# A change to a kernel

A Trainium2 kernel in Tile for eight cores. Each change is traced through the code before it is run; then its result is given, and at the end why.

## The inputs

From the reference program:

~~~python
D_MODEL = 2048
BATCH = 1
SEQ = 256
DEPTH = 1
HEAD_DIM = 128
N_HEADS_A = 8
N_HEADS_B = 8
D_A = N_HEADS_A * HEAD_DIM
D_B = N_HEADS_B * HEAD_DIM
D_MIX = D_A + D_B
IDX_HEADS = 16
IDX_DIM = 64
DSA_TOPK_MAX = 256
MOBA_BLOCK = 256
MOBA_TOPK_MAX = 3
DSA_Q_CHUNK = 64
MOBA_Q_CHUNK = 16
RMS_EPS = 1e-6
NEG_INF = -1e30
COL_WIDTHS = [D_A, D_A, D_A, D_A,
              IDX_HEADS * IDX_DIM, IDX_DIM, IDX_HEADS,
              D_B, D_B, D_B, D_B]
D_IN = sum(COL_WIDTHS)
COL_SPLITS = [int(s) for s in np.cumsum(COL_WIDTHS)[:-1]]
kernel_name = "hybrid_dsa_moba_adaln_block"
_drawn_inputs = setup_float32
def setup_float32(seed: int = 0) -> dict:
    key = jax.random.key(0)
    ks = jax.random.split(key, 12)
    nrm = jax.random.normal
    x = nrm(ks[0], (BATCH, SEQ, D_MODEL), jnp.float32)
    c = nrm(ks[1], (BATCH, D_MODEL), jnp.float32)
    w_ada = nrm(ks[2], (DEPTH, D_MODEL, 3 * D_MODEL), jnp.float32) * (0.5 * D_MODEL ** -0.5)
    b_ada = 0.01 * nrm(ks[3], (DEPTH, 3 * D_MODEL), jnp.float32)
    g_norm = 1.0 + 0.02 * nrm(ks[4], (DEPTH, D_MODEL), jnp.float32)
    w_in = nrm(ks[5], (DEPTH, D_MODEL, D_IN), jnp.float32) * D_MODEL ** -0.5
    q_norm_a = 1.0 + 0.02 * nrm(ks[6], (DEPTH, HEAD_DIM), jnp.float32)
    k_norm_a = 1.0 + 0.02 * nrm(ks[7], (DEPTH, HEAD_DIM), jnp.float32)
    k_norm_idx = 1.0 + 0.02 * nrm(ks[8], (DEPTH, IDX_DIM), jnp.float32)
    q_norm_b = 1.0 + 0.02 * nrm(ks[9], (DEPTH, HEAD_DIM), jnp.float32)
    k_norm_b = 1.0 + 0.02 * nrm(ks[10], (DEPTH, HEAD_DIM), jnp.float32)
    w_out = nrm(ks[11], (DEPTH, D_MIX, D_MODEL), jnp.float32) * D_MIX ** -0.5
    return {"x": x, "c": c, "w_ada": w_ada, "b_ada": b_ada, "g_norm": g_norm, "w_in": w_in,
            "q_norm_a": q_norm_a, "k_norm_a": k_norm_a, "k_norm_idx": k_norm_idx,
            "q_norm_b": q_norm_b, "k_norm_b": k_norm_b, "w_out": w_out}
def setup_float32(seed=0):
    import zlib
    import numpy as np
    out = dict(_drawn_inputs(seed))
    spreads = {}
    factors = {'b_ada': 7.178,
     'g_norm': 5.366,
     'q_norm_a': 8.0,
     'k_norm_a': 8.0,
     'k_norm_idx': 7.349,
     'q_norm_b': 8.0,
     'k_norm_b': 8.0}
    for name, (base, spread) in spreads.items():
        noise = np.random.default_rng([zlib.crc32(name.encode()), seed]).standard_normal(out[name].shape)
        drawn = base * np.exp(spread * noise) if base else spread * noise
        out[name] = __import__('jax').numpy.asarray(drawn.astype(out[name].dtype))
    for name, factor in factors.items():
        out[name] = (out[name] * factor).astype(out[name].dtype)
    return out
def setup_inputs():
    return {k: jnp.asarray(v).astype(jnp.bfloat16) for k, v in setup_float32(0).items()}
~~~

## The kernel

This version passes the check below.

~~~python
from concourse import mybir
import concourse.bass as bass
import numpy as np
BF = mybir.dt.bfloat16
F32 = mybir.dt.float32
F16 = mybir.dt.float16
AF = mybir.ActivationFunctionType
OP = mybir.AluOpType
AX = mybir.AxisListType
ALL = [list(range(8))]
M8 = ("core_a", "core_b", "hbm")
NEG = -1e30
def input_shard_spec():
    return {
        "x": (None, None, M8),
        "g_norm": (None, M8),
        "w_out": (None, None, M8),
    }
def _tables():
    h = np.arange(16)
    pc = np.zeros((8, 128, 12), np.float32)
    causal = np.zeros((8, 64, 128), np.float32)
    for j in range(8):
        pc[j, :, 0] = -(2.0 ** -(2 * (j % 4) + 1))
        pc[j, :, 1] = -(2.0 ** -(2 * (j % 4) + 2))
        pc[j, :, 2] = float(j < 4)
        pc[j, :, 3] = float(j >= 4)
        pc[j, 64 + h, 4 + (h // 2) % 4] = 1.0
        pc[j, 64 + h, 8 + (h // 8) * 2 + h % 2] = 1.0
        for u in range(2):
            for t in range(2):
                for i in range(16):
                    row = 128 * t + 16 * j + i
                    key = 128 * u + np.arange(128)
                    causal[j, 32 * u + 16 * t + i] = np.where(key <= row, 0.0, NEG)
    return pc, causal
def kernel(tc, ins, outs):
    nc = tc.nc
    out = outs[0]
    pc_np, causal_np = _tables()
    pc_d = nc.inline_tensor(pc_np, name="pct")
    causal_d = nc.inline_tensor(causal_np.astype(mybir.dt.np(BF)), name="causalt")
    SYNC = mybir.DependencyInfo(mybir.DependencyClass.Sync, mybir.DependencyReason.DATA)
    def after(a, b):
        tc.add_manual_dep(a.ins, b.ins.name, SYNC, reason="dma order")
    pid = nc.sync.partition_id()
    pida = nc.scalar.partition_id()
    w_in = ins["w_in"][0].rearrange("(k p) n -> p k n", p=128)
    w_idx = ins["w_in"][0].rearrange("(k t p) n -> p k t n", p=128, t=2)
    w_ada = ins["w_ada"][0].rearrange("(p k) n -> p k n", p=128)
    b_ada = ins["b_ada"]
    from contextlib import ExitStack
    ET = mybir.EngineType
    with ExitStack() as es:
        es.enter_context(tc.manual_schedule(engines={ET.PE, ET.Activation, ET.DVE, ET.SP}))
        sb = es.enter_context(tc.sbuf_pool(name="sb", bufs=1))
        pp = es.enter_context(tc.psum_pool(name="pp", bufs=8))
        def T(shape, dt, name):
            return sb.tile(shape, dt, name=name)
        def P(shape, dt=F32):
            return pp.tile(shape, dt, name="bank", tag="bank")
        def coll(name, dst, src, **kw):
            with tc.collective(replica_groups=ALL, shared_outs=[dst], sems=1, stream=name) as cc:
                inc = cc.remote_dma_broadcast_einops(dst, src, remote_sem=cc.sems[0], **kw)
                cc.wait_inc(cc.sems[0], inc, acquire=[dst])
        nc.scalar.preload_act_table_set("natural_log_exp_and_others")
        eps = T([128, 4], F32, "eps")
        nc.vector.memset(eps[:, 0:1], 1e-6)
        ones_bf = T([128, 512], BF, "ones_bf")
        nc.vector.memset(ones_bf[:], 1.0)
        ident_t = T([128, 128], F32, "ident")
        ident = ident_t[:]
        nc.vector.memset(ident, 1.0)
        nc.gpsimd.affine_select(out=ident, in_=ident, pattern=[[-1, 128]], compare_op=OP.is_equal, fill=0.0, base=0, channel_multiplier=1)
        ones_g = T([128, 128], F32, "ones_g")
        nc.vector.memset(ones_g[:], 1.0)
        rB = T([128, 128], BF, "rB")
        causal = T([128, 128], BF, "causal")
        ksq = T([128, 32], F32, "ksq")
        wl = T([128, 4, 32], F32, "wl")
        selp = T([128, 2, 128], F32, "selp")
        for z in (rB, causal, ksq, wl, selp):
            nc.vector.memset(z[:], 0.0)
        x_sb = T([128, 2, 256], BF, "x_sb")
        nc.scalar.dma_start(out=x_sb[:], in_=ins["x"][0].rearrange("(t p) n -> p t n", p=128))
        c_sb = T([128, 16], BF, "c_sb")
        nc.scalar.dma_start(out=c_sb[:], in_=ins["c"][0].rearrange("(p k) -> p k", p=128))
        ada = T([128, 2, 16, 256], BF, "ada")
        def load_ada(s, k0, k1):
            return nc.sync.dma_start(out=ada[:, s, k0:k1],
                                     in_=w_ada[:, k0:k1, bass.ds(pid * 256 + 2048 * s, 256)])
        load_ada(0, 0, 8)
        load_ada(0, 8, 12)
        ss = T([128, 2], F32, "ss")
        junk = T([128, 2, 256], F32, "junk")
        nc.scalar.activation(out=junk[:, 0], in_=x_sb[:, 0], func=AF.Square, accum_out=ss[:, 0:1])
        ss_op = nc.vector.scalar_tensor_tensor(out=junk[:, 1], in0=x_sb[:, 1], scalar=1.0, in1=x_sb[:, 1], op0=OP.mult, op1=OP.mult, accum_out=ss[:, 1:2])
        ssa = T([128, 8, 2], F32, "ssa")
        coll("X", ssa[:], ss[:], repeat="R p f -> S p R f")
        after(load_ada(0, 12, 16), ss_op)
        load_ada(1, 0, 8)
        pc = T([128, 12], F32, "pc")
        nc.sync.dma_start(out=pc[:], in_=pc_d[bass.ds(pid, 1)].rearrange("o p f -> p (o f)"))
        rA = T([4, 256], BF, "rA")
        nc.sync.dma_start(out=rA[0:3], in_=b_ada[0].rearrange("(s n) -> s n", s=3)[:, bass.ds(pid * 256, 256)])
        nc.sync.dma_start(out=rA[3:4], in_=ins["g_norm"][:, :])
        load_ada(1, 8, 16)
        widx = T([128, 2, 1104], BF, "widx")
        nc.sync.dma_start(out=widx[:], in_=w_idx[:, bass.ds(pid, 1), :, 4096:5200].rearrange("p o t n -> p (o t) n"))
        w4 = T([128, 4, 16, 256], BF, "w4")
        def load_w4(s, hf, k0=0, k1=8):
            k0, k1 = 8 * hf + k0, 8 * hf + k1
            return nc.sync.dma_start(
                out=w4[:, s, k0:k1],
                in_=w_in[:, k0:k1, bass.ds((pid // 4) * 4176 + pid * 256 + 1024 * s, 256)])
        load_w4(0, 0)
        for i, n in enumerate(["q_norm_a", "k_norm_a", "q_norm_b", "k_norm_b"]):
            nc.sync.dma_start(out=rB[i:i + 1], in_=ins[n][:, :])
        nc.sync.dma_start(out=rB[4:5, 0:64], in_=ins["k_norm_idx"][:, :])
        nc.sync.dma_start(out=causal[0:64], in_=causal_d[bass.ds(pid, 1)].rearrange("o p f -> p (o f)"))
        ident_bf = T([128, 128], BF, "ident_bf")
        nc.vector.tensor_copy(out=ident_bf[:], in_=ident)
        ss = T([128, 2], F32, "ss")
        junk = T([128, 256], F32, "junk")
        warm = P([128, 512])
        def heat(n):
            for _ in range(n):
                nc.tensor.matmul(warm[:], lhsT=ones_bf[:, 0:128], rhs=ones_bf[:], start=True, stop=True)
        dist = T([128, 2, 256], BF, "dist")
        nc.gpsimd.iota(dist[:], pattern=[[128, 2], [-1, 256]], base=0, channel_multiplier=1, allow_small_or_imprecise_dtypes=True)
        nc.gpsimd.affine_select(out=dist[:], in_=dist[:], pattern=[[128, 2], [-1, 256]], compare_op=OP.is_ge, fill=1e32, base=0, channel_multiplier=1)
        ce = T([128, 16], F32, "ce")
        nc.scalar.activation(out=ce[:], in_=c_sb[:], func=AF.Exp, scale=-1.0)
        nc.vector.tensor_scalar(out=ce[:], in0=ce[:], scalar1=1.0, scalar2=None, op0=OP.add)
        nc.vector.reciprocal(out=ce[:], in_=ce[:])
        cs = T([128, 16], F32, "cs")
        nc.vector.tensor_tensor(out=cs[:], in0=ce[:], in1=c_sb[:], op=OP.mult)
        chl = T([128, 16, 2], F16, "chl")
        nc.vector.tensor_copy(out=chl[:, :, 0], in_=cs[:])
        nc.vector.tensor_tensor(out=chl[:, :, 1], in0=cs[:], in1=chl[:, :, 0], op=OP.subtract)
        for u in range(2):
            nc.vector.tensor_reduce(out=selp[:, u, 32 * u:32 * u + 32], in_=ident.rearrange("p (b m) -> p m b", b=4), axis=AX.X, op=OP.add)
        aps = P([128, 2, 2, 2])
        def matvec(s, hf):
            for t in range(2):
                for k in range(8 * hf, 8 * hf + 8):
                    nc.tensor.matmul(aps[:, s, t], lhsT=ada[:, s, k, 128 * t:128 * t + 128], rhs=chl[:, k],
                                     start=(s == 0 and t == 0 and k == 0), stop=(k == 15), skip_group_check=True)
        matvec(0, 0)
        matvec(0, 1)
        sst = T([128, 2], F32, "sst")
        nc.vector.tensor_reduce(out=sst[:], in_=ssa[:].rearrange("p r t -> p t r"), axis=AX.X, op=OP.add)
        rstd = T([128, 2], F32, "rstd")
        nc.scalar.activation(out=rstd[:], in_=sst[:], func=AF.Ln, scale=1.0 / 2048, bias=eps[:, 0:1])
        nc.scalar.activation(out=rstd[:], in_=rstd[:], func=AF.Exp, scale=-0.5)
        xn = T([128, 2, 256], F32, "xn")
        for t in range(2):
            nc.vector.tensor_scalar(out=xn[:, t], in0=x_sb[:, t], scalar1=rstd[:, t:t + 1], scalar2=None, op0=OP.mult)
        xT = [P([128, 256]) for _ in range(2)]
        for t in range(2):
            for r in range(2):
                nc.tensor.transpose(xT[t][:, 128 * r:128 * r + 128], xn[:, r, 128 * t:128 * t + 128], ident)
        matvec(1, 0)
        vps = P([128, 2, 4], BF)
        for t in range(2):
            nc.tensor.transpose(vps[:, t], rA[:, 128 * t:128 * t + 128], ident_bf[0:4, 0:4])
        vec = T([128, 2, 4], F32, "vec")
        nc.vector.tensor_copy(out=vec[:], in_=vps[:])
        nc.vector.tensor_scalar(out=vec[:, :, 1], in0=vec[:, :, 1], scalar1=1.0, scalar2=None, op0=OP.add)
        bg1 = T([128, 2], F32, "bg1")
        nc.vector.tensor_tensor(out=bg1[:], in0=vec[:, :, 1], in1=vec[:, :, 3], op=OP.mult)
        shf = T([128, 2], F32, "shf")
        nc.vector.tensor_reduce(out=shf[:], in_=aps[:, 0], axis=AX.X, op=OP.add)
        nc.vector.tensor_tensor(out=shf[:], in0=shf[:], in1=vec[:, :, 0], op=OP.add)
        heat(2)
        matvec(1, 1)
        heat(3)
        gsc = T([128, 2], F32, "gsc")
        nc.vector.tensor_reduce(out=gsc[:], in_=aps[:, 1], axis=AX.X, op=OP.add)
        for t in range(2):
            nc.vector.tensor_scalar(out=gsc[:, t:t + 1], in0=gsc[:, t:t + 1], scalar1=vec[:, t, 3:4], scalar2=bg1[:, t:t + 1], op0=OP.mult, op1=OP.add)
        hi = T([128, 2, 256], F16, "hi")
        lo = T([128, 2, 256], F16, "lo")
        h32 = T([128, 2, 256], F32, "h32")
        nc.scalar.activation(out=hi[:, 0], in_=xT[0][:], func=AF.Identity, scale=gsc[:, 0:1], bias=shf[:, 0:1])
        nc.vector.tensor_scalar(out=hi[:, 1], in0=xT[1][:], scalar1=gsc[:, 1:2], scalar2=shf[:, 1:2], op0=OP.mult, op1=OP.add)
        nc.scalar.activation(out=h32[:, 0], in_=xT[0][:], func=AF.Identity, scale=gsc[:, 0:1], bias=shf[:, 0:1])
        nc.vector.tensor_scalar(out=h32[:, 1], in0=xT[1][:], scalar1=gsc[:, 1:2], scalar2=shf[:, 1:2], op0=OP.mult, op1=OP.add)
        hT = T([128, 8, 2, 256], F16, "hT")
        coll("H", hT[:].rearrange("p r t n -> p r (t n)"), hi[:].rearrange("p t n -> p (t n)"), repeat="R p f -> S p R f")
        for t in range(2):
            nc.vector.tensor_tensor(out=lo[:, t], in0=h32[:, t], in1=hi[:, t], op=OP.subtract)
        def part(ps, lw, passes=(0, 1)):
            for i in passes:
                for t in range(2):
                    nc.tensor.matmul(ps, lhsT=lw(t), rhs=(hi, lo)[i][:, t], start=(i == 0 and t == 0), stop=(i == 1 and t == 1))
        def spread(eng, dst, ps):
            o = dst.rearrange("p s (t i) -> p t s i", t=2)
            i_ = ps.rearrange("p (t s i) -> p t s i", t=2, s=8)
            if eng == 0:
                return nc.vector.tensor_copy(out=o, in_=i_)
            return nc.scalar.copy(out=o, in_=i_)
        sk = T([80, 8, 32], F32, "sk")
        kps = P([80, 256])
        klw = lambda t: widx[:, t, 1024:1104]
        qps = {(0, b): P([128, 256]) for b in range(2)}
        qlw = lambda g, b: lambda t: widx[:, t, 512 * g + 128 * b:512 * g + 128 * b + 128]
        part(kps[:], klw, (0,))
        for b in range(2):
            part(qps[0, b][:], qlw(0, b), (0,))
        part(kps[:], klw, (1,))
        spread(0, sk[:], kps[:])
        rk = T([80, 8, 32], F32, "rk")
        coll("K", rk[:], sk[:], rearrange="R p S f -> S p R f")
        rq, sqs = [], []
        for g in range(2):
            sqs.append(T([128, 8, 4, 32], F32, f"sq{g}"))
            rq.append(T([128, 8, 4, 32], F32, f"rq{g}"))
        def q_part(g, b):
            if (g, b) in qps:
                part(qps[g, b][:], qlw(g, b), (1,))
            else:
                qps[g, b] = P([128, 256])
                part(qps[g, b][:], qlw(g, b))
            return spread(1 - b % 2, sqs[g][:, :, b], qps[g, b][:])
        def q_send(g):
            coll(f"Q{g}", rq[g][:].rearrange("p r a b -> p r (a b)"), sqs[g][:].rearrange("p s a b -> p s (a b)"), rearrange="R p S f -> S p R f")
        for b in range(4):
            q0_evac = q_part(0, b)
        q_send(0)
        after(load_w4(0, 1, 0, 4), q0_evac)
        for b in range(3):
            q_part(1, b)
        kw = T([80, 32], F32, "kw")
        nc.vector.tensor_reduce(out=kw[:], in_=rk[:].rearrange("p r b -> p b r"), axis=AX.X, op=OP.add)
        nc.vector.tensor_tensor(out=ksq[0:64], in0=kw[0:64], in1=kw[0:64], op=OP.mult)
        nc.vector.tensor_tensor(out=wl[64:80], in0=kw[64:80].unsqueeze(1).broadcast_to([16, 4, 32]), in1=pc[64:80, 4:8].unsqueeze(2).broadcast_to([16, 4, 32]), op=OP.mult)
        q_evac = q_part(1, 3)
        q_send(1)
        def proj(s, ps, k0, k1, hs=(0, 1)):
            for h in hs:
                for k in range(k0, k1):
                    nc.tensor.matmul(ps[:, h], lhsT=w4[:, s, k, 128 * h:128 * h + 128], rhs=hT[:, k // 2, k % 2],
                                     start=(k == 0 and h == 0), stop=(k == 15), skip_group_check=True)
        def squares(s, ps):
            sq = T([128, 2, 256], BF, f"psq{s}")
            nc.scalar.activation(out=sq[:], in_=ps[:], func=AF.Square)
            return sq
        qproj = P([128, 2, 256])
        kproj = P([128, 2, 256])
        proj(0, qproj, 0, 3, (0,))
        kss = P([128, 32])
        nc.tensor.matmul(kss[:], lhsT=ones_g[:], rhs=ksq[:], start=True, stop=True)
        wvp = P([128, 4])
        nc.tensor.matmul(wvp[:], lhsT=wl[:].rearrange("p b r -> p (b r)"), rhs=pc[:, 8:12], start=True, stop=True)
        nps = P([128, 5])
        nc.tensor.matmul(nps[:], lhsT=rB[:], rhs=ident_bf[:, 0:5], start=True, stop=True)
        nv = T([128, 5], F32, "nv")
        nc.vector.tensor_copy(out=nv[:], in_=nps[:])
        gsel = T([128, 2], F32, "gsel")
        nc.vector.tensor_scalar(out=gsel[:], in0=nv[:, 0:2], scalar1=pc[:, 2:3], scalar2=None, op0=OP.mult)
        gsel2 = T([128, 2], F32, "gsel2")
        nc.vector.scalar_tensor_tensor(out=gsel2[:], in0=nv[:, 2:4], scalar=pc[:, 3:4], in1=gsel[:], op0=OP.mult, op1=OP.add)
        gqk = T([128, 1], F32, "gqk")
        nc.vector.scalar_tensor_tensor(out=gqk[:], in0=gsel2[:, 0:1], scalar=128.0 ** -0.5, in1=gsel2[:, 1:2], op0=OP.mult, op1=OP.mult)
        proj(0, qproj, 3, 8, (0,))
        kr = T([64, 32], F32, "kr")
        nc.scalar.activation(out=kr[:], in_=kss[0:64], func=AF.Ln, scale=1.0 / 64, bias=eps[0:64, 0:1])
        nc.scalar.activation(out=kr[:], in_=kr[:], func=AF.Exp, scale=-0.5)
        db = T([128, 2, 3, 128], BF, "db")
        for h in range(2):
            nc.scalar.mul(db[:, h, 0], dist[:, 0, 0:128], pc[:, h:h + 1])
            nc.scalar.mul(db[:, h, 1:3].rearrange("p u f -> p (u f)"), dist[:, 1], pc[:, h:h + 1])
        kn = T([128, 32], F32, "kn")
        nc.vector.scalar_tensor_tensor(out=kn[0:64], in0=kw[0:64], scalar=nv[0:64, 4:5], in1=kr[:], op0=OP.mult, op1=OP.mult)
        kn_op = nc.vector.tensor_copy(out=kn[64:128], in_=kn[0:64])
        kall = T([128, 8, 32], F32, "kall")
        coll("KN", kall[:], kn[:], repeat="R p f -> S p R f")
        wv = T([128, 4], F32, "wv")
        nc.vector.tensor_copy(out=wv[:], in_=wvp[:])
        wo = T([128, 16, 256], BF, "wo")
        w_out = ins["w_out"][0].rearrange("(k p) n -> p k n", p=128)
        after(load_w4(0, 1, 4, 8), kn_op)
        for s, hf in ((1, 0), (1, 1), (3, 0), (3, 1), (2, 0), (2, 1)):
            load_w4(s, hf)
        nc.sync.dma_start(out=wo[:, 0:4], in_=w_out[:, 0:4])
        proj(0, qproj, 0, 8, (1,))
        proj(0, qproj, 8, 12)
        kv = kall[:].rearrange("p r (t i) -> p t r i", t=2)
        score = P([128, 128])
        nc.tensor.matmul(score[:], lhsT=ident_bf[:], rhs=causal[:], start=True, stop=False, skip_group_check=True)
        qTs = []
        for g in range(2):
            qTs.append(T([128, 4, 32], F32, f"qT{g}"))
            nc.vector.tensor_reduce(out=qTs[g][:], in_=rq[g][:].rearrange("p r a b -> p a b r"), axis=AX.X, op=OP.add)
        for g in range(2):
            lgs = [P([128, 256]) for _ in range(2)]
            for e in range(2):
                nc.tensor.matmul(lgs[e][:].rearrange("p (t r i) -> p t r i", t=2, r=8),
                                 lhsT=qTs[g][64 * e:64 * e + 64].rearrange("p b r -> p (b r)"),
                                 rhs=kv[64 * e:64 * e + 64], start=True, stop=True)
            rl = T([128, 256], F32, f"rl{g}")
            nc.scalar.activation(out=rl[:], in_=lgs[0][:], func=AF.Relu)
            a1 = T([128, 256], F32, f"a1{g}")
            a2 = T([128, 256], F32, f"a2{g}")
            if g == 0:
                nc.vector.tensor_scalar(out=a1[:], in0=lgs[1][:], scalar1=0.0, scalar2=wv[:, 1:2], op0=OP.max, op1=OP.mult)
                nc.vector.scalar_tensor_tensor(out=a2[:], in0=rl[:], scalar=wv[:, 0:1], in1=a1[:], op0=OP.mult, op1=OP.add)
                a20 = a2
            else:
                rl1 = T([128, 256], F32, "rl11")
                nc.scalar.activation(out=rl1[:], in_=lgs[1][:], func=AF.Relu)
                nc.vector.scalar_tensor_tensor(out=a1[:], in0=rl[:], scalar=wv[:, 2:3], in1=a20[:], op0=OP.mult, op1=OP.add)
                nc.vector.scalar_tensor_tensor(out=a2[:], in0=rl1[:], scalar=wv[:, 3:4], in1=a1[:], op0=OP.mult, op1=OP.add)
        proj(0, qproj, 12, 16)
        qsq = squares(0, qproj)
        q16 = T([128, 2, 256], F16, "q16")
        nc.scalar.copy(out=q16[:], in_=qproj[:])
        def head_sum(a, last):
            for u in range(2):
                nc.tensor.matmul(score[:], lhsT=selp[:, u], rhs=a[:, 128 * u:128 * u + 128], start=False, stop=(last and u == 1), skip_group_check=True)
        proj(1, kproj, 0, 6, (0,))
        head_sum(a2, True)
        proj(1, kproj, 6, 8, (0,))
        wk = T([64, 128], F32, "wk")
        tk = T([64, 64], F32, "tk")
        for i in range(8):
            src = score if i == 0 else wk
            nc.vector.max(out=tk[:, 8 * i:8 * i + 8], in_=src[0:64])
            if i < 7:
                nc.vector.match_replace(out=wk[:], in_to_replace=tk[:, 8 * i:8 * i + 8], in_values=src[0:64], imm_value=-3e38)
        tks = T([64, 64], F32, "tks")
        nc.vector.tensor_copy(out=tks[0:32], in_=tk[32:64])
        nc.vector.tensor_copy(out=tks[32:64], in_=tk[0:32])
        tm = T([64, 64], F32, "tm")
        nc.vector.tensor_tensor(out=tm[:], in0=tk[:], in1=tks[:, ::-1], op=OP.max)
        th = T([64, 1], F32, "th")
        nc.vector.tensor_reduce(out=th[:], in_=tm[:], axis=AX.X, op=OP.min)
        mk = T([64, 128], BF, "mk")
        mk_op = nc.vector.tensor_scalar(out=mk[:], in0=score[0:64], scalar1=th[:], scalar2=NEG, op0=OP.is_lt, op1=OP.mult)
        ma = T([128, 4, 128], BF, "ma")
        coll("M", ma[:], mk[:], repeat="R (a i) f -> S (R i) a f", sizes={"a": 4})
        after(nc.sync.dma_start(out=wo[:, 4:16], in_=w_out[:, 4:16]), mk_op)
        adag = T([128, 16, 256], BF, "adag")
        for hf in range(2):
            nc.sync.dma_start(out=adag[:, 8 * hf:8 * hf + 8], in_=w_ada[:, 8 * hf:8 * hf + 8, bass.ds(pid * 256 + 4096, 256)])
        proj(1, kproj, 0, 8, (1,))
        rqp = P([128, 2, 2])
        for t in range(2):
            for h in range(2):
                nc.tensor.matmul(rqp[:, t, h:h + 1], lhsT=qsq[:, h, 128 * t:128 * t + 128], rhs=ones_bf[:, 0:1],
                                 start=(t == 0 and h == 0), stop=True, skip_group_check=True)
        rqn = T([128, 2, 2], F32, "rqn")
        nc.scalar.activation(out=rqn[:], in_=rqp[:], func=AF.Ln, scale=1.0 / 128, bias=eps[:, 0:1])
        nc.scalar.activation(out=rqn[:], in_=rqn[:], func=AF.Exp, scale=-0.5)
        proj(1, kproj, 8, 16)
        ksq2 = squares(1, kproj)
        kraw = T([128, 2, 256], F32, "kraw")
        nc.scalar.mul(kraw[:], kproj[:], gqk[:])
        zps = [P([128, 256]) for _ in range(2)]
        ze = T([128, 2, 256], F32, "ze")
        zs = T([128, 2, 256], F32, "zs")
        def zproj(h, k0, k1):
            for k in range(k0, k1):
                nc.tensor.matmul(zps[h][:], lhsT=w4[:, 3, k, 128 * h:128 * h + 128], rhs=hT[:, k // 2, k % 2],
                                 start=(k == 0), stop=(k == 15))
        zproj(0, 0, 6)
        ssp = P([128, 2, 256])
        nc.tensor.matmul(ssp[:], lhsT=ones_bf[:, 0:128], rhs=ksq2[:], start=True, stop=True)
        kr2 = T([128, 2, 256], F32, "kr2")
        nc.scalar.activation(out=kr2[:], in_=ssp[:], func=AF.Ln, scale=1.0 / 128, bias=eps[:, 0:1])
        nc.scalar.activation(out=kr2[:], in_=kr2[:], func=AF.Exp, scale=-0.5)
        k16 = T([128, 2, 256], F16, "k16")
        nc.vector.tensor_tensor(out=k16[:], in0=kraw[:], in1=kr2[:], op=OP.mult)
        zproj(0, 6, 16)
        zproj(1, 0, 8)
        def silu_z(h, steps):
            e = ze[:, h]
            if 0 in steps:
                nc.vector.tensor_scalar(out=e, in0=zps[h][:], scalar1=-40.0, scalar2=None, op0=OP.max)
                nc.scalar.activation(out=e, in_=e, func=AF.Exp, scale=-1.0)
            if 1 in steps:
                nc.scalar.activation(out=e, in_=e, func=AF.Ln, bias=1.0)
            if 2 in steps:
                nc.scalar.activation(out=e, in_=e, func=AF.Exp, scale=-1.0)
        vps2 = [P([128, 256]) for _ in range(2)]
        def vproj(t, k0, k1):
            for k in range(k0, k1):
                nc.tensor.matmul(vps2[t][:], lhsT=hT[:, k // 2, k % 2, 128 * t:128 * t + 128], rhs=w4[:, 2, k],
                                 start=(k == 0), stop=(k == 15))
        v = T([128, 2, 256], BF, "v")
        qk = []
        for t in range(2):
            ps = P([128, 2, 128 * (t + 1)])
            for h in range(2):
                nc.tensor.matmul(ps[:, h], lhsT=q16[:, h, 128 * t:128 * t + 128], rhs=k16[:, h, 0:128 * (t + 1)],
                                 start=(h == 0), stop=True, skip_group_check=True)
            qk.append(ps)
        zproj(1, 8, 16)
        B, S = [], []
        nms = []
        def scores(t):
            b = T([128, 2, t + 1, 128], BF, f"bias{t}")
            for h in range(2):
                nc.vector.scalar_tensor_tensor(
                    out=b[:, h], in0=ma[:, 1::2] if t else ma[:, 0:1], scalar=pc[:, 2:3],
                    in1=db[:, h, t:2 * t + 1], op0=OP.mult, op1=OP.add)
            B.append(b)
            sc = T([128, 2, 128 * (t + 1)], F32, f"sc{t}")
            for h in range(2):
                nc.vector.scalar_tensor_tensor(out=sc[:, h], in0=qk[t][:, h], scalar=rqn[:, t, h:h + 1],
                                               in1=B[t][:, h].rearrange("p u f -> p (u f)"), op0=OP.mult, op1=OP.add)
            S.append(sc)
            nms.append(T([128, 2], F32, f"nm{t}"))
            nc.vector.tensor_reduce(out=nms[t][:], in_=sc[:], axis=AX.X, op=OP.max, negate=True)
        silu_z(0, (0, 1, 2))
        scores(0)
        silu_z(1, (0, 1))
        scores(1)
        pr, dgs, ys, ls = [], [], [], []
        for t in range(2):
            n = 128 * (t + 1)
            p = T([128, 2, n], BF, f"p{t}")
            l = T([128, 2], F32, f"l{t}")
            for h in range(2):
                nc.scalar.activation(out=p[:, h], in_=S[t][:, h], func=AF.Exp, bias=nms[t][:, h:h + 1], accum_out=l[:, h:h + 1])
            pr.append(p)
            ls.append(l)
            if t == 0:
                silu_z(1, (2,))
        for t in range(2):
            dgs.append(T([128, 2, 128], BF, f"dg{t}"))
        def inv(t):
            rl = T([128, 2], F32, f"rl_{t}")
            nc.vector.reciprocal(out=rl[:], in_=ls[t][:])
            return rl
        def diag(t, h, rl):
            nc.vector.tensor_scalar(out=dgs[t][:, h], in0=ident, scalar1=rl[:, h:h + 1], scalar2=None, op0=OP.mult)
        rl0 = inv(0)
        for h in range(2):
            diag(0, h, rl0)
        for h in range(2):
            nc.vector.tensor_tensor(out=zs[:, h], in0=zps[h][:], in1=ze[:, h], op=OP.mult)
        def transp(t):
            pT = T([128, 2, t + 1, 128], BF, f"pT{t}")
            ptps = [P([128, t + 1, 128]) for _ in range(2)]
            for h in range(2):
                for u in range(t + 1):
                    nc.tensor.matmul(ptps[h][:, u], lhsT=pr[t][:, h, 128 * u:128 * u + 128], rhs=dgs[t][:, h], start=True, stop=True)
            nc.vector.tensor_copy(out=pT[:, 0], in_=ptps[0][:])
            if t == 0:
                nc.vector.tensor_copy(out=pT[:, 1], in_=ptps[1][:])
            else:
                nc.scalar.copy(out=pT[:, 1], in_=ptps[1][:])
            return pT
        def values(t, pT):
            op_ = P([128, 2, 128])
            for h in range(2):
                for u in range(t + 1):
                    nc.tensor.matmul(op_[:, h], lhsT=v[:, u, 128 * h:128 * h + 128], rhs=pT[:, h, u], start=(u == 0), stop=(u == t))
            y = T([128, 2, 128], BF, f"y{t}")
            nc.vector.tensor_tensor(out=y[:], in0=op_[:], in1=zs[:, :, 128 * t:128 * t + 128], op=OP.mult)
            ya = T([128, 8, 2, 128], BF, f"ya{t}")
            coll(f"Y{t}", ya[:].rearrange("p r a b -> p r (a b)"), y[:].rearrange("p a b -> p (a b)"), repeat="R p f -> S p R f")
            ys.append(ya)
        gps = P([128, 2, 2])
        def gate_part(t):
            for k in range(16):
                nc.tensor.matmul(gps[:, t], lhsT=adag[:, k, 128 * t:128 * t + 128], rhs=chl[:, k],
                                 start=(k == 0 and t == 0), stop=(k == 15), skip_group_check=True)
        vproj(0, 0, 16)
        nc.scalar.copy(out=v[:, 0], in_=vps2[0][:])
        pT0 = transp(0)
        vproj(1, 0, 5)
        rl1 = inv(1)
        diag(1, 0, rl1)
        values(0, pT0)
        diag(1, 1, rl1)
        vproj(1, 5, 10)
        pT1 = transp(1)
        vproj(1, 10, 16)
        nc.scalar.copy(out=v[:, 1], in_=vps2[1][:])
        gate_part(0)
        gate_part(1)
        gcol = T([128, 2], F32, "gcol")
        nc.vector.tensor_reduce(out=gcol[:], in_=gps[:], axis=AX.X, op=OP.add)
        nc.vector.tensor_tensor(out=gcol[:], in0=gcol[:], in1=vec[:, :, 2], op=OP.add)
        values(1, pT1)
        gcb = T([128, 2], BF, "gcb")
        nc.vector.tensor_copy(out=gcb[:], in_=gcol[:])
        gcl = T([128, 2], F32, "gcl")
        nc.vector.tensor_tensor(out=gcl[:], in0=gcol[:], in1=gcb[:], op=OP.subtract)
        gd = T([128, 2, 2, 128], BF, "gd")
        for i in range(2):
            nc.vector.tensor_scalar(out=gd[:, 0, i], in0=ident, scalar1=gcol[:, i:i + 1], scalar2=None, op0=OP.mult)
            nc.scalar.activation(out=gd[:, 1, i], in_=ident, func=AF.Identity, scale=gcl[:, i:i + 1])
        gate = T([128, 256], F32, "gate")
        ogs = []
        for t in range(2):
            ops = [P([128, 128]) for _ in range(2)]
            for c in range(2):
                for k in range(16):
                    nc.tensor.matmul(ops[c][:], lhsT=ys[t][:, k // 2, k % 2], rhs=wo[:, k, 128 * c:128 * c + 128], start=(k == 0), stop=(k == 15))
                if t == 0 and c == 0:
                    gbp = P([128, 256])
                    for i in range(2):
                        nc.tensor.matmul(gbp[:], lhsT=ones_bf[:, 0:128], rhs=gd[:, i].rearrange("p a b -> p (a b)"), start=(i == 0), stop=(i == 1))
                    nc.scalar.copy(out=gate[:], in_=gbp[:])
            gy = T([128, 256], F32, f"gy{t}")
            og = T([128, 8, 256], BF, f"og{t}")
            for c in range(2):
                o = T([128, 128], BF, f"o{t}{c}")
                cs_ = slice(128 * c, 128 * c + 128)
                nc.vector.tensor_tensor(out=gy[:, cs_], in0=ops[c][:], in1=gate[:, cs_], op=OP.mult)
                o_op = nc.vector.tensor_tensor(out=o[:], in0=gy[:, cs_], in1=x_sb[:, t, cs_], op=OP.add)
                coll(f"O{t}{c}", og[:, :, cs_], o[:], repeat="R p f -> S p R f")
            ogs.append(og)
        for t in range(2):
            st = nc.sync.dma_start(out=out[0, 128 * t:128 * t + 128, :], in_=ogs[t][:].rearrange("p r f -> p (r f)"))
            if t == 0:
                after(st, o_op)
~~~

## The check

Each version is built for the chip and then run in the instruction-level simulator with its race detector on. The run must end, and the outputs must be finite and agree with the reference within bounds. A version can fail by a data race, a semaphore race, a deadlock, NaN or inf, wrong values, a read of memory that it has not written, or a refusal by the build. The simulator fills memory that was never written with NaN and refuses most reads of bytes that still belong to an earlier tile. Tile gives a tile its slot at its first write; tiles of one tag take their slots in the order in which the code first writes them, while other ready work may be reordered; a deadlock over slots is found when the kernel is built.

## Change 1, to the kernel above

~~~diff
--- before.py
+++ after.py
@@ -340,10 +340,12 @@
         mk_op = nc.vector.tensor_scalar(out=mk[:], in0=score[0:64], scalar1=th[:], scalar2=NEG, op0=OP.is_lt, op1=OP.mult)
         ma = T([128, 4, 128], BF, "ma")
         coll("M", ma[:], mk[:], repeat="R (a i) f -> S (R i) a f", sizes={"a": 4})
-        after(nc.sync.dma_start(out=wo[:, 4:16], in_=w_out[:, 4:16]), mk_op)
         adag = T([128, 16, 256], BF, "adag")
         for hf in range(2):
-            nc.sync.dma_start(out=adag[:, 8 * hf:8 * hf + 8], in_=w_ada[:, 8 * hf:8 * hf + 8, bass.ds(pid * 256 + 4096, 256)])
+            ld = nc.sync.dma_start(out=adag[:, 8 * hf:8 * hf + 8], in_=w_ada[:, 8 * hf:8 * hf + 8, bass.ds(pid * 256 + 4096, 256)])
+            if hf == 0:
+                after(ld, mk_op)
+        nc.sync.dma_start(out=wo[:, 4:12], in_=w_out[:, 4:12])
         proj(1, kproj, 0, 8, (1,))
         rqp = P([128, 2, 2])
         for t in range(2):
@@ -374,15 +376,17 @@
         nc.vector.tensor_tensor(out=k16[:], in0=kraw[:], in1=kr2[:], op=OP.mult)
         zproj(0, 6, 16)
         zproj(1, 0, 8)
+        zc = T([128, 2, 256], F32, "zc")
         def silu_z(h, steps):
             e = ze[:, h]
             if 0 in steps:
-                nc.vector.tensor_scalar(out=e, in0=zps[h][:], scalar1=-40.0, scalar2=None, op0=OP.max)
-                nc.scalar.activation(out=e, in_=e, func=AF.Exp, scale=-1.0)
+                nc.scalar.activation(out=e, in_=zps[h][:], func=AF.Exp, scale=-1.0)
+                nc.gpsimd.tensor_scalar(out=e, in0=e, scalar1=1e17, scalar2=None, op0=OP.min)
+                nc.scalar.copy(out=zc[:, h], in_=zps[h][:])
             if 1 in steps:
                 nc.scalar.activation(out=e, in_=e, func=AF.Ln, bias=1.0)
-            if 2 in steps:
                 nc.scalar.activation(out=e, in_=e, func=AF.Exp, scale=-1.0)
+                nc.gpsimd.tensor_tensor(out=zs[:, h], in0=zc[:, h], in1=e, op=OP.mult)
         vps2 = [P([128, 256]) for _ in range(2)]
         def vproj(t, k0, k1):
             for k in range(k0, k1):
@@ -399,59 +403,56 @@
         zproj(1, 8, 16)
         B, S = [], []
         nms = []
-        def scores(t):
+        def bias(t):
             b = T([128, 2, t + 1, 128], BF, f"bias{t}")
-            for h in range(2):
-                nc.vector.scalar_tensor_tensor(
-                    out=b[:, h], in0=ma[:, 1::2] if t else ma[:, 0:1], scalar=pc[:, 2:3],
-                    in1=db[:, h, t:2 * t + 1], op0=OP.mult, op1=OP.add)
+            nc.vector.scalar_tensor_tensor(
+                out=b[:], in0=(ma[:, 1::2] if t else ma[:, 0:1]).unsqueeze(1).broadcast_to([128, 2, t + 1, 128]),
+                scalar=pc[:, 2:3], in1=db[:, :, t:2 * t + 1], op0=OP.mult, op1=OP.add)
             B.append(b)
-            sc = T([128, 2, 128 * (t + 1)], F32, f"sc{t}")
-            for h in range(2):
-                nc.vector.scalar_tensor_tensor(out=sc[:, h], in0=qk[t][:, h], scalar=rqn[:, t, h:h + 1],
-                                               in1=B[t][:, h].rearrange("p u f -> p (u f)"), op0=OP.mult, op1=OP.add)
-            S.append(sc)
+            S.append(T([128, 2, 128 * (t + 1)], F32, f"sc{t}"))
+        def scores(t, h):
+            nc.vector.scalar_tensor_tensor(out=S[t][:, h], in0=qk[t][:, h], scalar=rqn[:, t, h:h + 1],
+                                           in1=B[t][:, h].rearrange("p u f -> p (u f)"), op0=OP.mult, op1=OP.add)
+        def rowmax(t):
             nms.append(T([128, 2], F32, f"nm{t}"))
-            nc.vector.tensor_reduce(out=nms[t][:], in_=sc[:], axis=AX.X, op=OP.max, negate=True)
-        silu_z(0, (0, 1, 2))
-        scores(0)
-        silu_z(1, (0, 1))
-        scores(1)
-        pr, dgs, ys, ls = [], [], [], []
-        for t in range(2):
-            n = 128 * (t + 1)
-            p = T([128, 2, n], BF, f"p{t}")
+            nc.vector.tensor_reduce(out=nms[t][:], in_=S[t][:], axis=AX.X, op=OP.max, negate=True)
+        pr, dgs, ys, ls, y_ops = [], [], [], [], []
+        for t in range(2):
+            dgs.append(T([128, 2, 128], BF, f"dg{t}"))
+        def exps(t):
+            p = T([128, 2, 128 * (t + 1)], BF, f"p{t}")
             l = T([128, 2], F32, f"l{t}")
             for h in range(2):
                 nc.scalar.activation(out=p[:, h], in_=S[t][:, h], func=AF.Exp, bias=nms[t][:, h:h + 1], accum_out=l[:, h:h + 1])
             pr.append(p)
             ls.append(l)
-            if t == 0:
-                silu_z(1, (2,))
-        for t in range(2):
-            dgs.append(T([128, 2, 128], BF, f"dg{t}"))
         def inv(t):
             rl = T([128, 2], F32, f"rl_{t}")
             nc.vector.reciprocal(out=rl[:], in_=ls[t][:])
-            return rl
-        def diag(t, h, rl):
-            nc.vector.tensor_scalar(out=dgs[t][:, h], in0=ident, scalar1=rl[:, h:h + 1], scalar2=None, op0=OP.mult)
-        rl0 = inv(0)
-        for h in range(2):
-            diag(0, h, rl0)
-        for h in range(2):
-            nc.vector.tensor_tensor(out=zs[:, h], in0=zps[h][:], in1=ze[:, h], op=OP.mult)
+            for h in range(2):
+                nc.vector.tensor_scalar(out=dgs[t][:, h], in0=ident, scalar1=rl[:, h:h + 1], scalar2=None, op0=OP.mult)
+        silu_z(0, (0,))
+        silu_z(0, (1,))
+        bias(0)
+        scores(0, 0)
+        scores(0, 1)
+        rowmax(0)
+        silu_z(1, (0,))
+        exps(0)
+        silu_z(1, (1,))
+        bias(1)
+        scores(1, 0)
+        inv(0)
+        scores(1, 1)
+        rowmax(1)
         def transp(t):
             pT = T([128, 2, t + 1, 128], BF, f"pT{t}")
             ptps = [P([128, t + 1, 128]) for _ in range(2)]
             for h in range(2):
                 for u in range(t + 1):
                     nc.tensor.matmul(ptps[h][:, u], lhsT=pr[t][:, h, 128 * u:128 * u + 128], rhs=dgs[t][:, h], start=True, stop=True)
-            nc.vector.tensor_copy(out=pT[:, 0], in_=ptps[0][:])
-            if t == 0:
-                nc.vector.tensor_copy(out=pT[:, 1], in_=ptps[1][:])
-            else:
-                nc.scalar.copy(out=pT[:, 1], in_=ptps[1][:])
+            (nc.vector.tensor_copy if t else nc.scalar.copy)(out=pT[:, 0], in_=ptps[0][:])
+            nc.scalar.copy(out=pT[:, 1], in_=ptps[1][:])
             return pT
         def values(t, pT):
             op_ = P([128, 2, 128])
@@ -459,7 +460,7 @@
                 for u in range(t + 1):
                     nc.tensor.matmul(op_[:, h], lhsT=v[:, u, 128 * h:128 * h + 128], rhs=pT[:, h, u], start=(u == 0), stop=(u == t))
             y = T([128, 2, 128], BF, f"y{t}")
-            nc.vector.tensor_tensor(out=y[:], in0=op_[:], in1=zs[:, :, 128 * t:128 * t + 128], op=OP.mult)
+            y_ops.append(nc.vector.tensor_tensor(out=y[:], in0=op_[:], in1=zs[:, :, 128 * t:128 * t + 128], op=OP.mult))
             ya = T([128, 8, 2, 128], BF, f"ya{t}")
             coll(f"Y{t}", ya[:].rearrange("p r a b -> p r (a b)"), y[:].rearrange("p a b -> p (a b)"), repeat="R p f -> S p R f")
             ys.append(ya)
@@ -469,23 +470,22 @@
                 nc.tensor.matmul(gps[:, t], lhsT=adag[:, k, 128 * t:128 * t + 128], rhs=chl[:, k],
                                  start=(k == 0 and t == 0), stop=(k == 15), skip_group_check=True)
         vproj(0, 0, 16)
+        pT0 = transp(0)
         nc.scalar.copy(out=v[:, 0], in_=vps2[0][:])
-        pT0 = transp(0)
+        exps(1)
         vproj(1, 0, 5)
-        rl1 = inv(1)
-        diag(1, 0, rl1)
         values(0, pT0)
-        diag(1, 1, rl1)
-        vproj(1, 5, 10)
+        after(nc.sync.dma_start(out=wo[:, 12:16], in_=w_out[:, 12:16]), y_ops[0])
+        inv(1)
+        vproj(1, 5, 16)
+        nc.scalar.copy(out=v[:, 1], in_=vps2[1][:])
         pT1 = transp(1)
-        vproj(1, 10, 16)
-        nc.scalar.copy(out=v[:, 1], in_=vps2[1][:])
         gate_part(0)
+        values(1, pT1)
         gate_part(1)
         gcol = T([128, 2], F32, "gcol")
         nc.vector.tensor_reduce(out=gcol[:], in_=gps[:], axis=AX.X, op=OP.add)
         nc.vector.tensor_tensor(out=gcol[:], in0=gcol[:], in1=vec[:, :, 2], op=OP.add)
-        values(1, pT1)
         gcb = T([128, 2], BF, "gcb")
         nc.vector.tensor_copy(out=gcb[:], in_=gcol[:])
         gcl = T([128, 2], F32, "gcl")
@@ -498,10 +498,10 @@
         ogs = []
         for t in range(2):
             ops = [P([128, 128]) for _ in range(2)]
-            for c in range(2):
-                for k in range(16):
+            for c, k0, k1 in ((0, 0, 12), (1, 0, 12), (0, 12, 16), (1, 12, 16)) if t == 0 else ((0, 0, 16), (1, 0, 16)):
+                for k in range(k0, k1):
                     nc.tensor.matmul(ops[c][:], lhsT=ys[t][:, k // 2, k % 2], rhs=wo[:, k, 128 * c:128 * c + 128], start=(k == 0), stop=(k == 15))
-                if t == 0 and c == 0:
+                if t == 0 and c == 1 and k0 == 0:
                     gbp = P([128, 256])
                     for i in range(2):
                         nc.tensor.matmul(gbp[:], lhsT=ones_bf[:, 0:128], rhs=gd[:, i].rearrange("p a b -> p (a b)"), start=(i == 0), stop=(i == 1))
~~~

### Trace

1. The hunks in order.
 a. The `adag` loads move ahead of `wo`. The first `adag` load takes the dependency on `mk_op`, and `wo[:, 4:16]` shrinks to `wo[:, 4:12]`.
 b. `silu_z` gains `zc` [128,2,256] F32 (2 KiB per partition). The clamp moves behind the exponential onto GpSimd, and `zs` is now written by GpSimd.
 c. `scores` splits into `bias`, `scores(t, h)` and `rowmax`. Both heads' bias becomes one broadcast instruction. `exps` and `inv` are reordered.
 d. The evacuations in `transp` change engine for t=0.
 e. `y_ops` is added, with a `wo[:, 12:16]` load after `y_ops[0]`.
 f. `exps(1)`, `inv(1)`, `gate_part` and `values(1)` are reordered.
 g. The output matmul for t=0 runs in four pieces: k 0–12 for c=0 and c=1, then 12–16 for each. `gbp` comes after the second piece.

2. Is every slice of `wo` loaded before use? The loads are `wo[:, 0:4]`, `wo[:, 4:12]` and `wo[:, 12:16]`: 4+8+4 = 16 slices, disjoint. The first two pieces read k=0..11 and the last two read 12..15. The third load precedes its readers in the code, so Tile tracks each read as a dependency on the DMA's completion. Its manual edge waits on `y_ops[0]`, appended by `values(0, pT0)` one line earlier. `y_ops[0]` depends on `op_` and `zs`, not on late `wo` bytes, so no cycle forms. The `wo[:, 4:12]` load loses its edge to `mk_op`, but it only fills untouched bytes of `wo`, so the removed edge guarded no data.

3. Is GpSimd legal in `silu_z`? It cannot touch PSUM, as the Trainium skill's PSUM page states. `tensor_scalar` reads and writes `ze[:, h]`; `tensor_tensor` reads `zc[:, h]` and `ze[:, h]` and writes `zs[:, h]`. All are SBUF F32 tiles. `zps[h]` is read only by ScalarE, through the Exp and the copy. `zc` is written in step 0, and both `silu_z(0,(0,))` and `silu_z(1,(0,))` precede their `(1,)` calls.

4. Can an inf pass into `e`? The removed clamp held z at -40, so e stopped near 2.35e17. Now Exp(-z) is taken raw. `g_norm` is scaled by 5.366, `w_in` has spread 2048^-0.5, and the modulation adds roughly 0.3 to a factor near 1. That gives z a spread of about 6. The largest of 256 × 1024 values per batch lies near five spreads, about 30 to 35, and exp(35) is near 1.6e15. Overflow needs z below -88. The `min` at 1e17 bounds `e`, and Ln(1e17 + 1) stays below the argument range already used. No NaN follows.

5. Do the new orders leave a value unwritten? For t=0: `bias(0)` appends `B[0]` and `S[0]`, both score calls fill `S[0]`, `rowmax(0)` makes `nms[0]`, and `exps(0)` reads them. For t=1: `bias(1)`, `scores(1, 0)`, `inv(0)`, `scores(1, 1)`, `rowmax(1)`, then `exps(1)` after `transp(0)`. `transp(0)` needs `pr[0]` and `dgs[0]`, from `exps(0)` and `inv(0)`. `transp(1)` needs `pr[1]` and `dgs[1]`, from `exps(1)` and `inv(1)`. `zs` is read by `y` after both `silu_z(·,(1,))` calls. All names exist when used.

6. Do the fixed engine orders form a cycle?
 - ACT: silu 0, silu 1 exp and copy, `exps(0)`, silu 1 tail, pT0 copies, `v[:, 0]`, `exps(1)`, `v[:, 1]`, half of pT1.
 - DVE: bias 0, scores 0, max 0, bias 1, score (1,0), `inv(0)`, score (1,1), max 1, y0, `inv(1)`, the other half of pT1, y1.
 - PE: vproj 0, transp 0, vproj 1 (0–5), values 0, vproj 1 (5–16), transp 1, gate 0, values 1, gate 1.

 `inv(0)` waits on `exps(0)`, which waits on max 0, earlier on DVE. The pT0 copies wait on transp 0, which waits on `inv(0)`. `exps(1)` waits on max 1, which stands after `inv(0)` and before y0. values 0 waits on pT0 and `v[:, 0]`. Every edge points backward. GpSimd's two operations per head depend only on earlier ACT work.

7. Does the PSUM tag, with 8 slots, lock up? From `zps` onward the first writes run zps0, ssp, zps1, qk0, qk1, vps2[0], two ptps, vps2[1], op, two ptps, gps, op, ops. `score`, `kproj`, `rqp` and `ssp` are all released by work that precedes the new section. The held set zps0, zps1, qk0, qk1, vps2[0], ptps, ptps, vps2[1] is exactly 8. The ninth, op of values 0, needs one release: zps0 is freed by the ACT copy in `silu_z(0,(0,))`, which depends on no later PE work. The first `transp` already waits on `inv(0)`, so qk0's readers have finished too. No slot cycle remains.

8. Do accumulation bits survive the interleaving? For t=0, `ops[0]` and `ops[1]` are separate tiles, hence separate banks. Each has `start` at k=0 and `stop` at k=15 only, and `gbp` opens a third bank between them. The skill's PSUM page confines a `first_mm` clear to one bank and its written quadrants, so the 12-step partial sum stays. `gps` is split by values 1, which writes another tile; its second half has no start and overwrites cleared columns.

9. Is the merged bias operand sound? For t=0, `ma[:, 0:1]` becomes [128,2,1,128], with `db[:, :, 0:1]`. For t=1, `ma[:, 1::2]` takes blocks 1 and 3 as [128,2,2,128] with a zero step over heads, and `db[:, :, 1:3]` matches. Values equal the old loop's. In t=1 the broadcast read has three free dimensions, steps 0, 256 and 1, beside a pointer scalar. The skill's scalar-operand page names a layout of three 3-D patterns without an immediate; it does not say which layout `scalar_tensor_tensor` takes. This access remains the doubtful one.

10. The ordering, slot and value questions close. `zc` adds 2 KiB, and the large weight tiles come to about 70 KiB per partition, far below the limit. The riskiest new access is the three-dimensional broadcast in `bias(1)`: its shape agrees with `b[:]` through `.broadcast_to([128, 2, t + 1, 128])`, and no printed line refuses it. The forecast is a pass, with a build refusal there as the main alternative.

Verdict before the run: it passes the check (chance of passing: 66 in 100).

### Result

The version was refused by the build.

~~~text
AssertionError: scalar_tensor_tensor: in0 lowers to [[512, 128], [0, 2], [256, 2], [1, 128]], which has 3 free dimensions of more than one element; the compiler back end takes at most two besides the partition dimension (contiguous dimensions merge: slice or rearrange the operand so that they do, or issue one scalar_tensor_tensor per outer index) (the compiler back end: "ScalarTensorTensor instruction requires 2D or 3D inputs")
~~~

## Trying a fix

Step 9 left this operand open, and the build decides it. Tile `ma` has rows of 512 elements in blocks of 128. In `bias(1)`, `ma[:, 1::2]` picks blocks 1 and 3, hence `[256, 2]` and `[1, 128]`, which do not merge because of the skipped block; the broadcast over heads adds `[0, 2]`. `[512, 128]` is the partition dimension, so three free dimensions remain where two are allowed. The merged `in0` set this off. `bias(0)` has only `[0, 2]` and `[1, 128]`; `db[:, :, 1:3]` merges into `[384, 2], [1, 256]`, and `b[:]` is contiguous. A repair can drop one outer dimension by issuing one instruction per outer index, as the message puts it. One instruction per key block `u` keeps the change's broadcast over heads; a loop over heads would restore the old form. The other `scalar_tensor_tensor` operands fit within two dimensions.

~~~diff
--- before.py
+++ after.py
@@ -406,7 +406,8 @@
         def bias(t):
             b = T([128, 2, t + 1, 128], BF, f"bias{t}")
-            nc.vector.scalar_tensor_tensor(
-                out=b[:], in0=(ma[:, 1::2] if t else ma[:, 0:1]).unsqueeze(1).broadcast_to([128, 2, t + 1, 128]),
-                scalar=pc[:, 2:3], in1=db[:, :, t:2 * t + 1], op0=OP.mult, op1=OP.add)
+            for u in range(t + 1):
+                nc.vector.scalar_tensor_tensor(
+                    out=b[:, :, u], in0=ma[:, 2 * u + t].unsqueeze(1).broadcast_to([128, 2, 128]),
+                    scalar=pc[:, 2:3], in1=db[:, :, t + u], op0=OP.mult, op1=OP.add)
             B.append(b)
             S.append(T([128, 2, 128 * (t + 1)], F32, f"sc{t}"))
~~~

Each `in0` now has `[0, 2]` and `[1, 128]`; `in1` and the output have two free dimensions as well. Index `2 * u + t` gives block 0 for t=0 and blocks 1 and 3 for t=1, and `t + u` gives the same `db` slices as before. No tile is added. What remains is a fault the refusal hid, in the GpSimd steps or the new engine orders; none shows in the code, so a pass is likely. Chance of passing: 86 in 100.

The patched version passed the check.

The pass confirms that splitting by key block removes the refusal and that no second fault in the change fails this check. The patch cures the fault for the check, though it was not run on a chip. It gives up the single bias instruction at t=1 and keeps the broadcast over heads. The forecast's "in1 and the output have two free dimensions as well" is false at t=0 for the output: `b[:, :, 0]` is contiguous there and merges into one.

## Why change 1 failed

The rule that decides comes from the build's message: a `scalar_tensor_tensor` operand may keep at most two free dimensions of more than one element, counted after contiguous ones merge. Before the change the loop over `h` protected these lines, since each call took one head and its operand held only the blocks and the elements within a block.

On a chip. The build refuses this version, so no program exists and nothing reaches a chip.

The trace in hindsight. Step 9 reached the place. It wrote "the broadcast read has three free dimensions, steps 0, 256 and 1" and called the access doubtful. Step 10 forecast a pass because the shapes agree and "no printed line refuses it", and named a refusal there as the main alternative. A matching shape does not settle how many dimensions an instruction takes. The older code issued one instruction per head, with two free dimensions at t=1. The change raised that count, so the operand's dimension limit was the question to settle.

Step 7 is also loose. Its list omits `gbp`, and it says "exactly 8" without showing that all eight tiles are live at once. Step 4 miscounts as well: the gate columns of both halves, `D_A` and `D_B`, make 256 × 2048 values, not 256 × 1024. None of this bears on the refusal, and the patched version passes with those lines unchanged.

To carry over. When a change gives a `scalar_tensor_tensor` call a new operand pattern, for example by folding a loop into a broadcast, write each operand's [step, count] list, merge contiguous dimensions, and check that at most two free dimensions above one element remain.
